# A change to a kernel

A Trainium2 kernel in raw Bass. Each change is traced through the code before it is run; then its result is given, and at the end why.

## The inputs

From the reference program:

~~~python
D_MODEL = 1024
BATCH = 1
SEQ = 512
DEPTH = 2
MEM_LEN = 256
HEAD_DIM = 64
N_SB_HEADS = 12
N_MEM_HEADS = 4
DIL_GROUPS = ((128, 1), (512, 4), (2048, 16))
HEADS_PER_GROUP = 4
N_DIL_HEADS = HEADS_PER_GROUP * len(DIL_GROUPS)
SB_WIDTH = N_SB_HEADS * HEAD_DIM
MEM_WIDTH = N_MEM_HEADS * HEAD_DIM
DIL_WIDTH = N_DIL_HEADS * HEAD_DIM
D_FF = 2816
CONV_WIDTH = 3
Q_BLOCK = 128
N_A_LAYERS = DEPTH // 2
N_B_LAYERS = DEPTH - N_A_LAYERS
EPS = 1e-6
ALIBI_MAX_BIAS = 8.0
kernel_name = "yoco_stickbreaking_dilated_hybrid"
_drawn_inputs = setup_inputs
def setup_inputs(seed: int = 0) -> dict:
    key = jax.random.key(seed)
    ks = jax.random.split(key, 24)
    def w(k, shape, fan_in):
        return jax.random.normal(k, shape, jnp.float32) * fan_in ** -0.5
    def gain(k, shape):
        return 1.0 + 0.02 * jax.random.normal(k, shape, jnp.float32)
    na, nb = N_A_LAYERS, N_B_LAYERS
    return {
        'x': jax.random.normal(ks[0], (BATCH, SEQ, D_MODEL), jnp.float32),
        'mem': jax.random.normal(ks[1], (BATCH, MEM_LEN, D_MODEL), jnp.float32),
        'a_norm_attn': gain(ks[2], (na, D_MODEL)),
        'a_w_in': w(ks[3], (na, D_MODEL, 3 * SB_WIDTH + MEM_WIDTH), D_MODEL),
        'a_w_out': w(ks[4], (na, SB_WIDTH + MEM_WIDTH, D_MODEL), SB_WIDTH + MEM_WIDTH),
        'a_norm_mem': gain(ks[5], (na, D_MODEL)),
        'a_w_mem_kv': w(ks[6], (na, D_MODEL, 2 * MEM_WIDTH), D_MODEL),
        'a_norm_ffn': gain(ks[7], (na, D_MODEL)),
        'a_ffn_up': w(ks[8], (na, D_MODEL, 2 * D_FF), D_MODEL),
        'a_ffn_conv': w(ks[9], (na, CONV_WIDTH, 2 * D_FF), CONV_WIDTH),
        'a_ffn_down': w(ks[10], (na, D_FF, D_MODEL), D_FF),
        'kv_norm': gain(ks[11], (D_MODEL,)),
        'w_kv_shared': w(ks[12], (D_MODEL, 2 * DIL_WIDTH), D_MODEL),
        'b_norm_attn': gain(ks[13], (nb, D_MODEL)),
        'b_w_in': w(ks[14], (nb, D_MODEL, DIL_WIDTH + MEM_WIDTH), D_MODEL),
        'b_w_out': w(ks[15], (nb, DIL_WIDTH + MEM_WIDTH, D_MODEL), DIL_WIDTH + MEM_WIDTH),
        'b_norm_mem': gain(ks[16], (nb, D_MODEL)),
        'b_w_mem_kv': w(ks[17], (nb, D_MODEL, 2 * MEM_WIDTH), D_MODEL),
        'b_norm_ffn': gain(ks[18], (nb, D_MODEL)),
        'b_ffn_up': w(ks[19], (nb, D_MODEL, 2 * D_FF), D_MODEL),
        'b_ffn_conv': w(ks[20], (nb, CONV_WIDTH, 2 * D_FF), CONV_WIDTH),
        'b_ffn_down': w(ks[21], (nb, D_FF, D_MODEL), D_FF),
        'final_norm': gain(ks[22], (D_MODEL,)),
    }
def setup_inputs(seed=0):
    import zlib
    import numpy as np
    out = dict(_drawn_inputs(seed))
    spreads = {}
    factors = {'a_norm_attn': 3.927,
     'a_norm_mem': 8.0,
     'a_norm_ffn': 3.849,
     'kv_norm': 8.0,
     'b_norm_attn': 8.0,
     'b_norm_mem': 8.0,
     'b_norm_ffn': 4.824,
     'final_norm': 2.828}
    for name, (base, spread) in spreads.items():
        noise = np.random.default_rng([zlib.crc32(name.encode()), seed]).standard_normal(out[name].shape)
        drawn = base * np.exp(spread * noise) if base else spread * noise
        out[name] = __import__('jax').numpy.asarray(drawn.astype(out[name].dtype))
    for name, factor in factors.items():
        out[name] = (out[name] * factor).astype(out[name].dtype)
    return out
~~~

## The kernel

This version passes the check below. Parts that the changes do not touch are left out, as marked.

~~~python
from contextlib import ExitStack
import numpy as np
import concourse.bass as bass
from concourse import mybir
F32 = mybir.dt.float32
F32R = mybir.dt.float32r
ALU = mybir.AluOpType
ACT = mybir.ActivationFunctionType
AX_X = mybir.AxisListType.X
P = 128
T = 512
D = 1024
KT = D // P
# ... lines 14 to 16 left out
PAIRS = 6
# ... lines 18 to 25 left out
SPLIT = 2
# ... lines 27 to 31 left out
N_OUTA = 28
# ... lines 33 to 65 left out
def build(nc, x, mem, a_norm_attn, a_w_in, a_w_out, a_norm_mem, a_w_mem_kv, a_norm_ffn, a_ffn_up, a_ffn_conv,
# ... lines 67 to 69 left out
    with ctx:
        def sb(name, shape, dt=F32):
            return ctx.enter_context(nc.sbuf_tensor(name, shape, dt))
        def sem(name):
            return ctx.enter_context(nc.semaphore(name))
        cs = sb("cs", [P, C_ALL - CS_FROM])
        cr = sb("cr", [P, C_R], F32R)
        hT = sb("hT", [P, KT, T])
# ... lines 78 to 80 left out
        w_hi = sb("w_hi", [P, SPLIT, D], F32R)
        w_lo = sb("w_lo", [P, SPLIT, D], F32R)
# ... lines 83 to 91 left out
        banks = [ctx.enter_context(nc.psum_tensor(f"bank{i}", [P, T], F32)) for i in range(8)]
# ... lines 93 to 103 left out
        oT_hi = ar[:, 0:4096].rearrange("p (k t) -> p k t", k=KT)
        oT_lo = ar[:, 4096:8192].rearrange("p (k t) -> p k t", k=KT)
# ... lines 106 to 160 left out
        ld_cst, ld_mem, ld_x, ld_g, ld_cw = (sem(n) for n in ("ld_cst", "ld_mem", "ld_x", "ld_g", "ld_cw"))
        raw_full = [sem(f"raw_full{i}") for i in range(RAW)]
        hi_done, lo_done = sem("hi_done"), sem("lo_done")
        tile_done = sem("tile_done")
        evicted = sem("evicted")
        cr_ready, tab_tr, tab_ready = sem("cr_ready"), sem("tab_tr"), sem("tab_ready")
        m_sq, m_var, m_exp, m_norm, m_tr, ym_hi, ym_lo = (sem(n) for n in ("m_sq", "m_var", "m_exp", "m_norm", "m_tr", "ym_hi", "ym_lo"))
        x_tr, h_ready, yhi, ylo, sq_done, ss_add = (sem(n) for n in ("x_tr", "h_ready", "yhi", "ylo", "sq_done", "ss_add"))
        ss_done, r_guess, r_ready = sem("ss_done"), sem("r_guess"), sem("r_ready")
        act_self, dve_self = sem("act_self"), sem("dve_self")
        kq_f, kq_hi, kq_lo = sem("kq_f"), sem("kq_hi"), sem("kq_lo")
        km_hi = sem("km_hi")
        vt_ready, vt_tr, v_hi, v_lo = sem("vt_ready"), sem("vt_tr"), sem("v_hi"), sem("v_lo")
        vv_zero = sem("vv_zero")
        ms_done, mmx, mexp, mpn, mt_done, mpt_hi, mpt_lo, mav, mo_hi, mo_ev = (sem(n) for n in (
            "ms_done", "mmx", "mexp", "mpn", "mt_done", "mpt_hi", "mpt_lo", "mav", "mo_hi", "mo_ev"))
        z_done, ln_done, sp_max, sp_acc, sp_hi, sp_lo, cum_done, w_exp, wt_hi, wt_lo, av_done, o_hi, o_ev = (sem(n) for n in (
            "z_done", "ln_done", "sp_max", "sp_acc", "sp_hi", "sp_lo", "cum_done", "w_exp", "wt_hi", "wt_lo", "av_done",
            "o_hi", "o_ev"))
        f_done = sem("f_done")
        tap_done, conv_half, conv_done, silu_done, prod_done, act_hi_done, act_lo_done, down_done = (sem(n) for n in (
            "tap_done", "conv_half", "conv_done", "silu_done", "prod_done", "act_hi_done", "act_lo_done", "down_done"))
        sc_done, bmax, bexp, co_gather, co_diff, co_exp, co_spread, co_back, scaled, bt_done, pt_hi, pt_lo, bav = (
# ... lines 184 to 189 stand in the diff
        selfcount = {"act": 0, "dve": 0}
        def tokens(ap, residues):
            return ap.rearrange("p (i r) -> p r i", r=4) if residues else by_tile(ap)
        def by_tile(ap):
            return ap.rearrange("p (r i) -> p r i", r=4)
        def ev_count(n):
            return n + 1 if n < N_DNA else n + 1 - 22
        UP = 6
        U = UP * PAIRS
        UNIT = [(3, 2), (1,), (0,)]
        def unit(u):
            j, i = divmod(u, UP)
            blocks = UNIT[i // 2]
            return j, i % 2, blocks, sum(T - P * a for a in blocks)
# ... lines 204 to 215 left out
        ATT_FILL = [(24 + 4 * t, 28 + 4 * t) if t < UP * (PAIRS - 1) else None for t in range(U + 5)]
        MEM_FILL.append(None)
        def finished(fill, n0=N_ATA):
            return [n0 + s // 8 for s in range(*fill) if s % 8 == 7] if fill else []
# ... lines 220 to 235 left out
        OUT_KS_B = [[0, 2, 4, 6], [7, 1, 3, 5]]
# ... lines 237 to 239 left out
        SEQ_B = [("P", 0, 0, 0, 5),
# ... lines 241 to 249 left out
                 ("T", 0, 0), ("T", 0, 1), ("W", 0, 2), ("W", 0, 3), ("P", 3, 2, 3, 6),
                 ("A", 0, 0), ("T", 0, 2), ("P", 3, 2, 6, 8), ("A", 0, 1), ("T", 0, 3), ("P", 4, 0, 0, 3),
                 ("A", 0, 2), ("P", 4, 0, 3, 5), ("A", 0, 3), ("W", 0, 4), ("W", 0, 5),
                 ("S", 3), ("P", 4, 0, 5, 8), ("V", 3), ("P", 4, 1, 0, 5),
                 ("T", 0, 4), ("T", 0, 5), ("W", 0, 6), ("W", 0, 7), ("P", 4, 1, 5, 8), ("P", 5, 0, 0, 1),
                 ("A", 0, 4), ("T", 0, 6), ("P", 5, 0, 1, 4), ("A", 0, 5), ("T", 0, 7), ("P", 5, 0, 4, 8),
# ... lines 256 to 258 left out
        SEQ_B += [("T", 1, 0), ("T", 1, 1), ("W", 1, 2), ("W", 1, 3)] + outs(3)
        for b in range(8):
            SEQ_B += [("A", 1, b)] + ([("T", 1, b + 2)] if b < 6 else []) + ([("W", 1, b + 4)] if b < 4 else []) + \
                ([("V", 5)] if b == 2 else []) + outs(3 if b < 7 else 0)
        SEQ_B += [("O", q, k) for q in (KT, KT + 1) for k in (7, 1, 3)] + [("O", KT, 5), ("O", KT + 1, 5)]
        SEQ_B += [("O", q, k) for q in range(KT + 2, 2 * KT) for k in OUT_KS_B[1]]
        def nb(jj, s):
# ... lines 266 to 276 stand in the diff
        def pair_v_bank(j):
            return banks[(N_ATA + 3 * j + 2) % 2][:].rearrange("p (k f) -> p k f", k=TT)
        def mem_value(n):
            return 2 * (n // 4) + n % 4 - 2
# ... lines 281 to 285 left out
        h_nat = hT[:].rearrange("p k t -> p (k t)").rearrange("p (t d) -> p t d", t=TT)
# ... lines 287 to 294 left out
        def half(hf):
            return slice(T * hf, T * (hf + 1))
# ... lines 297 to 305 left out
        def out_views(jp, b):
# ... lines 307 to 310 left out
            if g == 0:
                return oT_hi[a, j, :], oT_lo[a, j, :], OB[0:DH, :], hd
            hi, lo = (t[a, j, :].rearrange("p (i r) -> p i r", r=4) for t in (oT_hi, oT_lo))
            return hi, lo, OB[0:DH, :].rearrange("p (r i) -> p i r", r=4), hd
        def cols(w, c):
            return w[:, c:c + P].rearrange("(k p) f -> p k f", p=P)
        def tile_source(n):
            if n < N_QMA:
                return cols((a_w_mem_kv, b_w_mem_kv)[n // 4][0], P * (n % 4))
            if n < N_ATA:
                return cols(a_w_in[0], 3 * SBW + P * (n - N_QMA))
            if n < N_OUTA:
# ... lines 323 to 329 stand in the diff
                j, s = B_TILES[n - N_ATB]
                j = B_ORDER[j]
                return (cols(w_kv_shared, P * j), cols(b_w_in[0], P * j), cols(w_kv_shared, SBW + P * j))[s]
            u, e = divmod(n - N_OUTB, KT // 2)
# ... lines 334 to 394 left out
        def _(pool):
            def squares(e):
                for k in range(KT):
# ... lines 398 to 407 left out
                    else:
                        ins = nc.gpsimd.tensor_tensor(ss[:], ss[:], sq[:, k % 2, :], ALU.add)
# ... lines 410 to 413 left out
            for t in range(U + 4):
                if t >= 4:
# ... lines 416 to 420 left out
                    nc.gpsimd.tensor_scalar(ww[:, u % 2, 0, 0:n], wf[:, u % 2, 0:n], 1.0, 0.0,
                                            ALU.mult, ALU.add).then_inc(wt_hi, 1)
                if 1 <= t <= U:
# ... lines 424 to 432 left out
                    if blocks[0] == 3:
                        added += 1
                        nc.gpsimd.tensor_tensor(f[:, 2 * P:3 * P], f[:, 2 * P:3 * P], f[:, 0:P], ALU.add).then_inc(sp_acc, 1)
                        pool.wait_ge(sp_acc, added)
                    elif blocks[0] == 1:
                        added += 1
                        nc.gpsimd.tensor_tensor(f[:, P:3 * P], f[:, P:3 * P], sp_f32(u - 2)[:, P:3 * P],
                                                ALU.add).then_inc(sp_acc, 1)
                        pool.wait_ge(sp_acc, added)
                    nc.gpsimd.tensor_scalar(spb[:, 0, o:o + n], f, 1.0, 0.0, ALU.mult, ALU.add).then_inc(sp_hi, 1)
# ... lines 443 to 446 left out
        def _(act):
            def link(ins):
                selfcount["act"] += 1
                ins.then_inc(act_self, 1)
                act.wait_ge(act_self, selfcount["act"])
            def ring(n, m=None, turn=0):
                m = n if m is None else m
                act.wait_ge(raw_full[m % RAW], turn * 32 + 16 * (m // RAW + 1))
                if m >= SPLIT:
                    act.wait_ge(tile_done, n - (SPLIT - 1))
                nc.scalar.activation(w_hi[:, m % SPLIT, :], raw[:, m % RAW, :], ACT.Copy).then_inc(hi_done, 1)
            def absorb(e, k):
                c = 8 * e + k
                act.wait_ge(h_ready, c + 1)
                g = (G_A, G_FA, G_B, G_FB)[e]
                nc.scalar.activation(y_hi[:, k, :], hT[:, k, :], ACT.Copy, scale=gain(g, k)).then_inc(yhi, 1)
                if c >= 2:
                    act.wait_ge(ss_add, c - 1)
                nc.scalar.activation(sq[:, k % 2, :], hT[:, k, :], ACT.Square).then_inc(sq_done, 1)
# ... lines 466 to 520 left out
            def mem_o_high(i):
# ... lines 522 to 524 left out
                nc.scalar.activation(oT_hi[r:r + DH, 6 + m // 2, :], OB[0:DH, :], ACT.Copy).then_inc(mo_hi, 1)
# ... lines 526 to 532 left out
            def pair_v_high(j):
                if j >= 2:
                    act.wait_ge(av_done, UP * (j - 1))
                v_high(4 + j, vv_heads(j, 0), by_head(pair_v_bank(j)))
            def fill_events(fill):
                for n in finished(fill):
                    j, s = divmod(n - N_ATA, 3)
                    ring(n + 2)
                    if s < 2:
                        if j >= 2:
                            act.wait_ge(z_done, UP * (j - 1))
                        qk_high(2 + 2 * j + s, qk[:, j % 2, s, 0, :])
            ring(N_QMA + 2)
# ... lines 546 to 548 left out
            ring(N_QMA + 3)
            qk_high(1, qm[:, 0, 1, :])
            for g in range(6):
                mem_slot(0, g)
# ... lines 553 to 558 stand in the diff
                    n = unit(u)[3]
                    act.wait_ge(z_done, u + 1)
                    if u >= 2:
                        act.wait_ge(sp_max, u - 1)
                    e = ze[:, u % 2, 0:n]
                    link(nc.scalar.activation(e, ZB[u % 5][:, 0:n], ACT.Abs))
                    link(nc.scalar.activation(e, e, ACT.Exp, scale=-1.0))
# ... lines 566 to 570 left out
                    if u >= 2:
                        act.wait_ge(wt_lo, u - 1)
                    nc.scalar.activation(wf[:, u % 2, 0:n], ZB[u % 5][:, 0:n], ACT.Exp).then_inc(w_exp, 1)
# ... lines 574 to 586 stand in the diff
                    act.wait_ge(evicted, n + 1 - 22 * l)
                    nc.scalar.activation(cb[:, m % 2, :], ub[:, m % 2, :], ACT.Copy, scale=f).then_inc(tap_done, 1)
                def pair(q, n, m, turn, fa, fg):
# ... lines 590 to 608 left out
                for j in range(2, 6):
                    ring(n_dn + j)
                with act.Fori(0, 2) as i:
                    for j in range(6):
                        ring(i * 6 + (n_dn + 6 + j), n_dn + 6 + j, i)
                for i in range(DX):
                    n = n_dn + DK + i
                    act.wait_ge(raw_full[n % RAW], 16 * (n // RAW + 1))
                    act.wait_ge(tile_done, n_dn + 2 * i + 2)
                    nc.scalar.activation(wx_hi[:, i, :], raw[:, n % RAW, :], ACT.Copy).then_inc(hi_done, 1)
                if l == 0:
                    for n in (N_QMB, N_QMB + 1):
                        act.wait_ge(raw_full[n % RAW], 16 * (n // RAW + 1))
                        act.wait_ge(tile_done, n_dn + DK + n % SPLIT - 1)
                        nc.scalar.activation(w_hi[:, n % SPLIT, :], raw[:, n % RAW, :], ACT.Copy).then_inc(hi_done, 1)
                    for what, k in Y_B:
                        if what == "y":
                            absorb(2, k)
                        else:
                            nc.scalar.activation(ykv_hi[:, k, :], hT[:, k, :], ACT.Copy,
# ... lines 629 to 696 left out
        def _(dve):
            def link(ins):
                selfcount["dve"] += 1
                ins.then_inc(dve_self, 1)
                dve.wait_ge(dve_self, selfcount["dve"])
            def ring(n, m=None):
                m = n if m is None else m
                dve.wait_ge(hi_done, n + 1)
                nc.vector.tensor_tensor(w_lo[:, m % SPLIT, :], raw[:, m % RAW, :], w_hi[:, m % SPLIT, :].bitcast(F32),
                                        ALU.subtract).then_inc(lo_done, 1)
            def absorb_low(e, k):
                g = (G_A, G_FA, G_B, G_FB)[e]
                dve.wait_ge(yhi, y_wait(e, k))
                nc.vector.scalar_tensor_tensor(out=y_lo[:, k, :], in0=hT[:, k, :], scalar=gain(g, k),
                                               in1=y_hi[:, k, :].bitcast(F32), op0=ALU.mult,
                                               op1=ALU.subtract).then_inc(ylo, 1)
            def rms(e):
# ... lines 714 to 718 left out
                ins = nc.vector.tensor_tensor(rT[:], rT[:], sqn, ALU.mult)
# ... lines 720 to 753 left out
            def x_tile(n):
                dve.wait_ge(x_tr, n + 1)
                nc.vector.tensor_copy(hT[:, n, :], banks[4 + n % 2][:]).then_inc(h_ready, 1)
            def mem_tile(n):
                l, f = divmod(n, 4)
                if f >= 2:
                    dve.wait_ge(tile_done, n + 1)
                    if f == 3 or l == 1:
                        dve.wait_ge(vt_tr, 2 * l + f - 2)
                    nc.vector.tensor_copy(m_vT, banks[n % 2][:, 0:M]).then_inc(evicted, 1)
                else:
                    dve.wait_ge(km_hi, 2 * l + f + 1)
                    nc.vector.tensor_tensor(km[l][:, 1, f, :], banks[n % 2][:, 0:M], km[l][:, 0, f, :].bitcast(F32),
                                            ALU.subtract).then_inc(evicted, 1)
# ... lines 768 to 778 left out
            def qk_float(i, n, scale, l=0, residues=False):
                dve.wait_ge(tile_done, n + 1)
                if i:
                    dve.wait_ge(kq_lo, i)
                nc.vector.scalar_tensor_tensor(out=by_tile(qkfs[l]), in0=tokens(banks[n % 2][:], residues), scalar=scale,
                                               in1=tokens(rT[:], residues), op0=ALU.mult,
                                               op1=ALU.mult).then_inc(evicted, 1)
                dve.wait_ge(evicted, ev_count(n))
                nc.vector.engine_nop().then_inc(kq_f, 1)
# ... lines 788 to 790 left out
            def v_float(iv, n, l=0, residues=False):
                dve.wait_ge(tile_done, n + 1)
                dve.wait_ge(vt_tr, iv)
                nc.vector.tensor_tensor(by_tile(vTs[l]), tokens(banks[n % 2][:], residues), tokens(rT[:], residues),
                                        ALU.mult).then_inc(evicted, 1)
            def mem_slot(l, g):
                if g >= 2:
# ... lines 798 to 801 left out
                    nc.vector.tensor_tensor(oT_lo[r:r + DH, 6 + m // 2, :], OB[0:DH, :],
                                            oT_hi[r:r + DH, 6 + m // 2, :].bitcast(F32), ALU.subtract).then_inc(mo_ev, 1)
# ... lines 804 to 809 left out
                if g < MH:
# ... lines 811 to 817 left out
                    link(nc.vector.reciprocal(st[:, 16:20], st[:, 12:16]))
# ... lines 819 to 822 left out
            def pair_v_low(j):
                v_low(4 + j, vv_heads(j, 1), vv_heads(j, 0), by_head(pair_v_bank(j)))
                dve.wait_ge(v_lo, 4 + j + 1)
                nc.vector.engine_nop().then_inc(evicted, 1)
            def fill_events(fill):
                for n in finished(fill):
                    j, s = divmod(n - N_ATA, 3)
                    if s < 2:
                        qk_float(2 + 2 * j + s, n, (QSCALE, 1.0)[s])
                    else:
                        dve.wait_ge(tile_done, n + 1)
                        dve.wait_ge(vt_tr, 4 + j)
                        nc.vector.tensor_tensor(vTs[0], banks[n % 2][:], rT[:], ALU.mult).then_inc(vt_ready, 1)
                    ring(n + 2)
                    if s < 2:
                        qk_low(2 + 2 * j + s, qk[:, j % 2, s, 1, :], qk[:, j % 2, s, 0, :])
            ring(N_QMA + 2)
# ... lines 840 to 844 left out
            ring(N_QMA + 3)
            qk_low(1, qm[:, 1, 1, :], qm[:, 0, 1, :])
            for g in range(6):
                mem_slot(0, g)
# ... lines 849 to 854 stand in the diff
                    hp, blocks, n = unit(u)[1:]
                    dve.wait_ge(sp_hi, u + 1)
                    o = sp_at(blocks[0], hp)
# ... lines 858 to 865 left out
                if 1 <= t <= U:
# ... lines 867 to 870 left out
                        dve.wait_ge(sp_lo, u - 1)
                    nc.vector.scalar_tensor_tensor(out=sp_f32(u), in0=ZB[u % 5][:, 0:n], scalar=0.0,
                                                   in1=ze[:, u % 2, 0:n], op0=ALU.max, op1=ALU.add).then_inc(sp_max, 1)
# ... lines 874 to 893 stand in the diff
                    if m >= N_UPA + 2:
                        dve.wait_ge(tap_done, c - 1)
                    u, o = ub[:, m % 2, :], cb[:, m % 2, :]
                    nc.vector.tensor_tensor(u, banks[m % 2][:], rT[:], ALU.mult).then_inc(evicted, 1)
                    ring(n + 2, m + 2)
                    dve.wait_ge(tap_done, c + 1)
                    nc.vector.scalar_tensor_tensor(out=o[:, 1:T], in0=u[:, 0:T - 1], scalar=taps[1], in1=o[:, 1:T],
                                                   op0=ALU.mult, op1=ALU.add).then_inc(conv_half, 1)
                    dve.wait_ge(conv_half, c + 1)
                    nc.vector.scalar_tensor_tensor(out=o[:, 2:T], in0=u[:, 0:T - 2], scalar=taps[0], in1=o[:, 2:T],
                                                   op0=ALU.mult, op1=ALU.add).then_inc(conv_done, 1)
# ... lines 905 to 921 left out
                for j in range(2, 6):
                    ring(n_dn + j)
                    if l == 1:
                        dve.wait_ge(act_lo_done, 2 * FT)
                        for k in (2 * j - 4, 2 * j - 3):
                            nc.vector.transpose(h_blk[:, :, :, k, :].rearrange("p c t q -> p t c q"),
                                                hT[:, k, :].rearrange("p (t c q) -> p t c q", t=TT, c=4)).then_inc(h_tr, 1)
                with dve.Fori(0, 2) as i:
                    for j in range(6):
                        ring(i * 6 + (n_dn + 6 + j), n_dn + 6 + j)
                for i in range(DX):
                    n = n_dn + DK + i
                    dve.wait_ge(hi_done, n + 1)
                    dve.wait_ge(tile_done, n_dn + 2 * DX + 2 * i + 2)
                    nc.vector.tensor_tensor(wx_lo[:, i, :], raw[:, n % RAW, :], wx_hi[:, i, :].bitcast(F32),
                                            ALU.subtract).then_inc(lo_done, 1)
                if l == 0:
                    ring(N_QMB)
                    ring(N_QMB + 1)
                    added = 0
                    for what, k in Y_B:
                        while added < min(k + 2, KT) and what == "y":
                            if added < KT - 1:
                                dve.wait_ge(f_done, added + 1)
                            else:
                                dve.wait_ge(tile_done, n_dn + FT)
                            nc.vector.tensor_tensor(hT[:, added, :], hT[:, added, :], banks[added][:],
                                                    ALU.add).then_inc(h_ready, 1)
                            added += 1
                        dve.wait_ge(h_ready, 16 + k + 1)
                        if what == "y":
                            absorb_low(2, k)
                        else:
                            dve.wait_ge(yhi, ykv_wait(k))
# ... lines 956 to 962 stand in the diff
                qk_float(14 + f, N_QMB + f, QSCALE, 1)
                ring(N_QMB + f + 2)
                qk_low(14 + f, qmB[:, 1, f, :], qmB[:, 0, f, :], 1)
            def pair_event(jj, s, a, b):
# ... lines 967 to 974 left out
                ring(n + 2)
# ... lines 976 to 979 left out
            def scores(jj):
                jp, g = divmod(jj, 3)
                for hp in range(2):
# ... lines 983 to 990 left out
                    link(nc.vector.tensor_scalar(biasB[:, 0:width], cs[:, c:c + width], slope(h), None, ALU.mult))
                    for i, (o, w) in enumerate(score_blocks(g, hp)):
                        link(nc.vector.tensor_tensor_reduce(
                            out=scB[:, o:o + w], in0=score_bank(g, hp, i, w), in1=biasB[:, width - w:width], scale=1.0,
                            scalar=-3e38, op0=ALU.add, op1=ALU.max, accum_out=smax[:, i:i + 1]))
# ... lines 996 to 998 left out
            def coefficients(jp):
                dve.wait_ge(bexp, 24 * (jp + 1))
                dve.wait_ge(co_gather, jp + 1)
                for x, dst in ((0, nmax), (1, den)):
                    link(nc.vector.tensor_copy(dst[:, 0, :, :], TR[:, 0:16].rearrange("p (r x h) -> p x h r", r=4, x=2)[:, x]))
                link(nc.vector.tensor_tensor(nmin, nmax[:, 0], nmax[:, 1], ALU.min))
                link(nc.vector.tensor_tensor(nmin, nmin, nmax[:, 2], ALU.min))
                for g in range(3):
                    ins = nc.vector.tensor_tensor(coef[:, g], nmin, nmax[:, g], ALU.subtract)
# ... lines 1008 to 1035 left out
            def output_low(jp, b):
                if BATCHES[b][3]:
                    hi, lo, src, hd = out_views(jp, b)
                    dve.wait_ge(o_hi, PAIRS + hd + 1)
                    nc.vector.tensor_tensor(lo, src, hi.bitcast(F32), ALU.subtract).then_inc(o_ev, 1)
            def out_event(q, k):
# ... lines 1042 to 1045 left out
                if x % 2:
                    dve.wait_ge(tile_done, n + 1)
                else:
                    dve.wait_ge(o_mm, q // 2 + 1)
                if u:
                    dve.wait_ge(o_sum, q)
                nc.vector.tensor_tensor(hT[:, x, :], hT[:, x, :], banks[x % 2][:], ALU.add).then_inc(o_sum, 1)
                dve.wait_ge(o_sum, q + 1)
                if u:
                    nc.vector.engine_nop().then_inc(h_ready, 1)
                if x % 2:
                    nc.vector.engine_nop().then_inc(evicted, 1)
# ... lines 1058 to 1075 left out
            for t in range(TT):
                for hf in range(2):
                    dve.wait_ge(fin_mm, 2 * t + hf + 1)
                    nc.vector.tensor_tensor(x_nat[:, t, half(hf)], banks[2 * t + hf][:], h_nat[:, t, half(hf)],
                                            ALU.add).then_inc(fin_x, 1)
# ... lines 1081 to 1083 left out
                    if hf == 0:
                        dve.wait_ge(fin_sq, 2 * t + 1)
                        nc.vector.tensor_scalar(fin_v0[:, t:t + 1], fin_s[:, 2 * t:2 * t + 1], 1.0 / D, EPS, ALU.mult,
                                                ALU.add).then_inc(fin_var, 1)
# ... lines 1088 to 1094 left out
        def _(pe):
            mm = nc.tensor.matmul
            def steps(n, m, ks, y, y_ready=None, width=T):
# ... lines 1098 to 1105 left out
                if KT - 1 in ks:
                    last.then_inc(tile_done, 1)
            def tile(n, m, l, y, y_ready=None, width=T):
                pe.wait_ge(lo_done, n + 1)
                if m >= 2:
                    pe.wait_ge(evicted, n - 1 - 22 * l)
                steps(n, m, range(KT), y, y_ready, width)
            def sum_squares(e):
# ... lines 1114 to 1117 left out
                mm(TR[:], nones, ss[:], start=True, stop=True).then_inc(ss_done, 1)
# ... lines 1119 to 1150 left out
            def x_transposes(n):
                pe.wait_ge(ld_x, 16)
                if n >= 2:
                    pe.wait_ge(h_ready, n - 1)
# ... lines 1155 to 1174 left out
            def mem_scores(i, km, last_q):
# ... lines 1176 to 1180 left out
                for qt in range(TT):
                    o = banks[2 + qt // 2][:, M * (qt % 2):M * (qt % 2) + M]
                    for s, (a, b) in enumerate(((0, 0), (0, 1), (1, 0))):
                        last = mm(o, qms[i // MH][r:r + DH, a, f, P * qt:P * (qt + 1)], km[r:r + DH, b, f, :],
# ... lines 1185 to 1195 left out
            def mem_values(i, vm):
# ... lines 1197 to 1199 left out
                for kt in range(2):
                    pe.wait_ge(mpt_lo, 2 * i + kt + 1)
                    for s, (a, b) in enumerate(((0, 0), (0, 1), (1, 0))):
                        last = mm(OB[0:DH, :], vm[:, a, kt, DH * m:DH * (m + 1)], pmTs[i // MH][:, b, kt, :],
# ... lines 1204 to 1212 left out
            def fill(span):
# ... lines 1214 to 1216 left out
                while s < span[1]:
                    n, k = N_ATA + s // 8, s % 8
                    e = min(span[1], s - k + 8)
                    if k == 0:
                        pe.wait_ge(lo_done, n + 1)
# ... lines 1222 to 1242 stand in the diff
                n = N_OUTB + e
                ks = OUT_KS_B[u]
                if k == ks[0]:
                    pe.wait_ge(lo_done, n + 1)
                    if q < 2:
                        pe.wait_ge(evicted, ev_count(N_OUTB - 2 + q))
                    else:
                        pe.wait_ge(o_sum, q - 1)
                if k < PAIRS:
                    pe.wait_ge(o_ev, PAIRS + 2 * B_ORDER.index(k) + 2)
# ... lines 1253 to 1255 left out
                w = [t[:, n % SPLIT, c:c + P] for t in (w_hi, w_lo)]
                mm(banks[h][:], w[0], oT_hi[:, k, :], start=(k == ks[0]), stop=False)
                mm(banks[h][:], w[0], oT_lo[:, k, :], start=False, stop=False)
                last = mm(banks[h][:], w[1], oT_hi[:, k, :], start=False, stop=(k == ks[-1]))
                if k == ks[-1]:
                    last.then_inc(tile_done if h else o_mm, 1)
# ... lines 1262 to 1266 left out
            def z_scores(t):
# ... lines 1268 to 1275 left out
                if t % UP == 0:
                    pe.wait_ge(kq_lo, 2 + 2 * j + 2)
                for a in blocks:
                    for s, (b, c) in enumerate(((0, 0), (0, 1), (1, 0))):
                        for hp in range(2):
                            r = DH * hp
                            o = ZB[(t + hp) % 5][:, in_unit(a):in_unit(a) + T - P * a]
                            mm(o, qk[r:r + DH, j % 2, 1, b, P * a:P * (a + 1)], qk[r:r + DH, j % 2, 0, c, P * a:T],
                               start=(s == 0 and a == blocks[0]), stop=False, skip_group_check=True)
                for u in (t, t + 1):
                    for a in blocks:
                        last = mm(ZB[u % 5][:, in_unit(a):in_unit(a) + P], ident_r, mask_r, start=False, stop=True,
                                  skip_group_check=True)
                    last.then_inc(z_done, 1)
            def values(u):
# ... lines 1291 to 1299 left out
                for a in blocks:
                    for s, (b, c) in enumerate(((0, 0), (0, 1), (1, 0))):
                        o = in_unit(a)
                        last = mm(OB[:, P * a:T], vv[:, j % 2, b, a, DH * hp:DH * hp + P],
                                  ww[:, u % 2, c, o:o + T - P * a], start=(hp == 0 and a == 3 and s == 0),
                                  stop=(hp == 1 and a == 0 and s == 2), skip_group_check=True)
                last.then_inc(av_done, 1)
            def later_sums(u):
# ... lines 1308 to 1311 left out
                nb = T - P * later
                o = sp_at(later, hp)
                m = nones_r if blocks[0] == 0 else nst_r
                for s in range(2):
                    mm(dst[:, n - nb:n], m, spb[:, s, o:o + nb], start=False, stop=False, skip_group_check=True)
                o = sp_at(blocks[0], hp)
                for s in range(2):
                    last = mm(dst[:, 0:n], ntri_r, spb[:, s, o:o + n], start=False, stop=(s == 1), skip_group_check=True)
                last.then_inc(cum_done, 1)
# ... lines 1321 to 1327 stand in the diff
                    z_scores(t)
                if 3 <= t < U + 3:
                    later_sums(t - 3)
                for j in v_due(ATT_FILL, t):
# ... lines 1332 to 1339 stand in the diff
                with pe.Fori(0, 7) as i:
                    for j in range(6):
                        tile(i * 6 + (n_up + 2 + j), n_up + 2 + j, l, y)
                def down(k, n, m, first):
# ... lines 1344 to 1346 left out
                    for f in range(KT):
                        w = [t[:, m % SPLIT, P * f:P * (f + 1)] for t in (w_hi, w_lo)]
                        for s, (a, b) in enumerate(((w[0], act_hi), (w[0], act_lo), (w[1], act_hi))):
                            last = mm(banks[f][:], a, b[:, kk, :], start=(first and s == 0), stop=(s == 2),
                                      skip_group_check=True)
                        last.then_inc(down_done if f < KT - 1 else tile_done, 1)
                def down_last(f):
                    for i in range(DX):
# ... lines 1355 to 1359 left out
                        for s, (a, b) in enumerate(((w[0], act_hi), (w[0], act_lo), (w[1], act_hi))):
                            last = mm(banks[f][:], a, b[:, k, :], start=False, stop=(s == 2), skip_group_check=True)
                        if f == KT - 1:
                            last.then_inc(tile_done, 1)
                    if f < KT - 1:
                        last.then_inc(f_done, 1)
                def down_natural(k, n):
                    pe.wait_ge(lo_done, n + 1)
                    pe.wait_ge(act_lo_done, FT * l + k + 1)
                    for t in range(TT):
                        a_hi, a_lo = (x[:, k, P * t:P * (t + 1)] for x in (act_hi, act_lo))
                        for s, (a, w) in enumerate(((a_hi, w_hi), (a_lo, w_hi), (a_hi, w_lo))):
                            for hf in range(2):
                                last = mm(banks[2 * t + hf][:], a, w[:, n % SPLIT, half(hf)], start=(k == 0 and s == 0),
                                          stop=False, skip_group_check=True)
                    last.then_inc(tile_done, 1)
                def down_natural_last(t, hf):
                    for i in range(DX):
# ... lines 1378 to 1382 left out
                        for s, (a, w) in enumerate(((a_hi, wx_hi), (a_lo, wx_hi), (a_hi, wx_lo))):
                            last = mm(banks[2 * t + hf][:], a, w[:, i, half(hf)], start=False,
                                      stop=(i == DX - 1 and s == 2), skip_group_check=True)
                    last.then_inc(fin_mm, 1)
                pe.wait_ge(evicted, ev_count(n_dn - 1))
# ... lines 1388 to 1394 left out
                        down_last(f)
                else:
                    for k in range(DK):
# ... lines 1398 to 1407 stand in the diff
            tile(N_QMB + 1, N_QMB + 1, 1, y)
            ykv = (ykv_hi, ykv_lo)
            def pair_steps(jj, s, a, b):
                n = nb(jj, s)
                ks = range(a, b)
                if jj == 0 and s == 0:
                    pe.wait_ge(ylo, ykv_wait(max(ks)))
                if 0 in ks:
                    pe.wait_ge(lo_done, n + 1)
                    pe.wait_ge(evicted, n - 1 - 22)
                steps(n, n, ks, (ykv, y, ykv)[s])
            def scores(jj):
                jp, g = divmod(jj, 3)
# ... lines 1421 to 1427 left out
                for i in range(4):
                    for s, (a, b) in enumerate(((0, 0), (0, 1), (1, 0))):
                        for hp in range(2):
# ... lines 1431 to 1433 left out
                            last = mm(score_bank(g, hp, i, w), qkB[jj][r, 1, a, P * i:P * (i + 1)],
# ... lines 1435 to 1437 left out
            def coefficients(jp):
                pe.wait_ge(bexp, 24 * (jp + 1))
                pe.wait_ge(v_lo, (13, 15)[jp])
                for i in range(4):
                    for r in range(4):
                        last = mm(TR[32 * i:32 * (i + 1), 4 * r:4 * r + 4], ident[:, r::4], own0[:, :, :, i],
# ... lines 1444 to 1451 left out
            def batch_transposes(jp, b):
                blocks = BATCHES[b][2]
                pe.wait_ge(scaled, 24 * jp + sum(len(set(x[2] for x in t[2])) for t in BATCHES[:b + 1]))
# ... lines 1455 to 1460 left out
            def batch_values(jp, b):
# ... lines 1462 to 1465 left out
                pe.wait_ge(o_ev, PAIRS + 6 * jp + heads)
# ... lines 1467 to 1497 left out
~~~

## The check

Each version is built for the chip and then run in the instruction-level simulator with its race detector on. The run must end, and the outputs must be finite and agree with the reference within bounds. A version can fail by a data race, a semaphore race, a deadlock, NaN or inf, wrong values, a read of memory that it has not written, or a refusal by the build. The simulator fills memory that was never written with NaN and refuses most reads of bytes that still belong to an earlier tile.

## Change 1, to the kernel above

~~~diff
--- before.py
+++ after.py
@@ -184,6 +184,7 @@
             sem(n) for n in ("sc_done", "bmax", "bexp", "co_gather", "co_diff", "co_exp", "co_spread", "co_back",
                              "scaled", "bt_done", "pt_hi", "pt_lo", "bav"))
         o_mm, o_sum = sem("o_mm"), sem("o_sum")
+        oa_mm, oa_sum = sem("oa_mm"), sem("oa_sum")
         ld_gf, h_tr, h_moved = sem("ld_gf"), sem("h_tr"), sem("h_moved")
         fin_mm, fin_x, fin_var, fin_sq, fin_guess, fin_out, stored = (sem(n) for n in (
             "fin_mm", "fin_x", "fin_var", "fin_sq", "fin_guess", "fin_out", "stored"))
@@ -266,11 +267,13 @@
             return N_ATB + B_TILES.index((jj, s))
         def pt_buffer(jp, b):
             return 1 if b % 2 and not (jp and b == len(BATCHES) - 1) else 0
-        OUT_KS = [6, 7] + list(range(PAIRS))
-        OUT_FILL = [(N_OUTA + x, k) for ks in (OUT_KS[:6], OUT_KS[6:7]) for x in range(2) for k in ks]
-        OUT_PER_SLOT = (1, 1, 1, 1, 1, 1, 2, 2, 1, 1, 2)
-        OUT_SLOT = {UP * (PAIRS - 1) + i: OUT_FILL[sum(OUT_PER_SLOT[:i]):sum(OUT_PER_SLOT[:i + 1])]
+        OUT_KS_A = [[0, 1, 2, 3], [6, 7, 4, 5]]
+        ahead = [(q, k) for q in range(KT) for k in OUT_KS_A[0]]
+        OUT_PER_SLOT = (3, 3, 3, 3, 3, 3, 3, 3, 3, 3, 2)
+        OUT_SLOT = {UP * (PAIRS - 1) + i: ahead[sum(OUT_PER_SLOT[:i]):sum(OUT_PER_SLOT[:i + 1])]
                     for i in range(len(OUT_PER_SLOT))}
+        OUT_REST = [(q, k) for q in (KT, KT + 1) for k in (6, 7, 4)] + [(KT, 5), (KT + 1, 5)] + \
+            [(q, k) for q in range(KT + 2, 2 * KT) for k in OUT_KS_A[1]]
         def v_due(fills, t):
             before = fills[t - 1] if t else None
             return [(n - N_ATA) // 3 for n in finished(before) if (n - N_ATA) % 3 == 2]
@@ -323,7 +326,8 @@
                 j, s = divmod(n - N_ATA, 3)
                 return cols(a_w_in[0], SBW * s + P * j)
             if n < N_UPA:
-                return cols(a_w_out[0], P * (n - N_OUTA))
+                u, e = divmod(n - N_OUTA, KT // 2)
+                return a_w_out[0, T * u:T * (u + 1), 2 * P * e:2 * P * (e + 1)].rearrange("(k p) f -> p k f", p=P)
             if n < N_ATB:
                 return cols(b_w_in[0], SBW + P * (n - N_QMB))
             if n < N_OUTB:
@@ -553,6 +557,13 @@
                 for j in v_due(MEM_FILL, g):
                     pair_v_high(j)
                 fill_events(MEM_FILL[g])
+            def out_event_a(q, k):
+                u, x = divmod(q, KT)
+                if k == OUT_KS_A[u][-1]:
+                    if x % 2:
+                        ring(N_OUTA + q // 2 + 2)
+                    if u:
+                        absorb(1, x)
             for t in range(U + 5):
                 if 1 <= t <= U:
                     u = t - 1
@@ -574,13 +585,14 @@
                 for j in v_due(ATT_FILL, t - 1) if t else ():
                     pair_v_high(j)
                 fill_events(ATT_FILL[t])
+                for q, k in OUT_SLOT.get(t, ()):
+                    out_event_a(q, k)
                 if t >= 5 and (t - 5) % UP == UP - 1:
                     j = (t - 5) // UP
                     act.wait_ge(av_done, t - 4)
                     nc.scalar.activation(oT_hi[:, j, :], OB[:], ACT.Copy).then_inc(o_hi, 1)
-            for k in range(KT):
-                ring(N_OUTA + k + 2)
-                absorb(1, k)
+            for q, k in OUT_REST:
+                out_event_a(q, k)
             def ffn(l, n_up, n_dn):
                 def tile(c, n, m, turn, f):
                     ring(n + 2, m + 2, turn)
@@ -849,6 +861,26 @@
                 for j in v_due(MEM_FILL, g):
                     pair_v_low(j)
                 fill_events(MEM_FILL[g])
+            def out_event_a(q, k):
+                u, x = divmod(q, KT)
+                n = N_OUTA + q // 2
+                if k != OUT_KS_A[u][-1]:
+                    return
+                if x % 2:
+                    dve.wait_ge(tile_done, n + 1)
+                else:
+                    dve.wait_ge(oa_mm, q // 2 + 1)
+                if u:
+                    dve.wait_ge(oa_sum, q)
+                nc.vector.tensor_tensor(hT[:, x, :], hT[:, x, :], banks[x % 2][:], ALU.add).then_inc(oa_sum, 1)
+                dve.wait_ge(oa_sum, q + 1)
+                if u:
+                    nc.vector.engine_nop().then_inc(h_ready, 1)
+                if x % 2:
+                    nc.vector.engine_nop().then_inc(evicted, 1)
+                    ring(n + 2)
+                if u:
+                    absorb_low(1, x)
             for t in range(U + 5):
                 if 2 <= t < U + 2:
                     u = t - 2
@@ -874,20 +906,13 @@
                 for j in v_due(ATT_FILL, t - 1) if t else ():
                     pair_v_low(j)
                 fill_events(ATT_FILL[t])
+                for q, k in OUT_SLOT.get(t, ()):
+                    out_event_a(q, k)
                 if t >= 5 and (t - 5) % UP == UP - 1:
                     j = (t - 5) // UP
                     dve.wait_ge(o_hi, j + 1)
                     nc.vector.tensor_tensor(oT_lo[:, j, :], OB[:], oT_hi[:, j, :].bitcast(F32),
                                             ALU.subtract).then_inc(o_ev, 1)
-            def out_proj(e, n0):
-                for k in range(KT):
-                    n = n0 + k
-                    dve.wait_ge(tile_done, n + 1)
-                    link(nc.vector.tensor_tensor(hT[:, k, :], hT[:, k, :], banks[n % 2][:], ALU.add))
-                    nc.vector.engine_nop().then_inc(h_ready, 1)
-                    nc.vector.engine_nop().then_inc(evicted, 1)
-                    ring(n + 2)
-                    absorb_low(e, k)
             def ffn(l, n_up, n_dn):
                 def tile(c, n, m, taps):
                     dve.wait_ge(tile_done, n + 1)
@@ -956,7 +981,8 @@
                             nc.vector.scalar_tensor_tensor(out=ykv_lo[:, k, :], in0=hT[:, k, :], scalar=gain(G_KV, k),
                                                            in1=ykv_hi[:, k, :].bitcast(F32), op0=ALU.mult,
                                                            op1=ALU.subtract).then_inc(ylo, 1)
-            out_proj(1, N_OUTA)
+            for q, k in OUT_REST:
+                out_event_a(q, k)
             ffn(0, N_UPA, N_DNA)
             rms(2)
             for f in range(2):
@@ -1222,21 +1248,28 @@
                         pe.wait_ge(evicted, n - 1)
                     steps(n, n, range(k, k + e - s), y)
                     s = e
-            def out_step(n, k):
-                ks = OUT_KS
+            def out_step_a(q, k):
+                u, x = divmod(q, KT)
+                e, h = divmod(q, 2)
+                n = N_OUTA + e
+                ks = OUT_KS_A[u]
                 if k == ks[0]:
                     pe.wait_ge(lo_done, n + 1)
-                    pe.wait_ge(evicted, n - 1)
+                    if q < 2:
+                        pe.wait_ge(evicted, ev_count(N_OUTA - 2 + q))
+                    else:
+                        pe.wait_ge(oa_sum, q - 1)
                 if k < PAIRS:
                     pe.wait_ge(o_ev, k + 1)
                 else:
                     pe.wait_ge(mo_ev, MH)
-                w = [t[:, n % SPLIT, P * k:P * (k + 1)] for t in (w_hi, w_lo)]
-                mm(banks[n % 2][:], w[0], oT_hi[:, k, :], start=(k == ks[0]), stop=False)
-                mm(banks[n % 2][:], w[0], oT_lo[:, k, :], start=False, stop=False)
-                last = mm(banks[n % 2][:], w[1], oT_hi[:, k, :], start=False, stop=(k == ks[-1]))
+                c = P * (k % 4 * 2 + h)
+                w = [t[:, n % SPLIT, c:c + P] for t in (w_hi, w_lo)]
+                mm(banks[h][:], w[0], oT_hi[:, k, :], start=(k == ks[0]), stop=False)
+                mm(banks[h][:], w[0], oT_lo[:, k, :], start=False, stop=False)
+                last = mm(banks[h][:], w[1], oT_hi[:, k, :], start=False, stop=(k == ks[-1]))
                 if k == ks[-1]:
-                    last.then_inc(tile_done, 1)
+                    last.then_inc(tile_done if h else oa_mm, 1)
             def out_step_b(q, k):
                 u, x = divmod(q, KT)
                 e, h = divmod(q, 2)
@@ -1321,7 +1354,7 @@
             for t in range(U + 5):
                 fill(ATT_FILL[t])
                 for n, k in OUT_SLOT.get(t, ()):
-                    out_step(n, k)
+                    out_step_a(n, k)
                 if 5 <= t < U + 5:
                     values(t - 5)
                 if t < U and t % 2 == 0:
@@ -1332,8 +1365,7 @@
                     v_transpose(4 + j, TT)
             def ffn(l, n_up, n_dn):
                 e = 2 * l + 1
-                if l:
-                    pe.wait_ge(o_sum, 2 * KT - 1)
+                pe.wait_ge(o_sum if l else oa_sum, 2 * KT - 1)
                 tile(n_up, n_up, l, y, lambda k: pe.wait_ge(ylo, y_wait(e, k)))
                 sum_squares(e)
                 tile(n_up + 1, n_up + 1, l, y)
@@ -1398,10 +1430,8 @@
                         down_natural(k, n_dn + k)
                     for q in range(2 * TT):
                         down_natural_last(*divmod(q, 2))
-            for x in range(KT):
-                for k in OUT_KS:
-                    if (N_OUTA + x, k) not in OUT_FILL:
-                        out_step(N_OUTA + x, k)
+            for q, k in OUT_REST:
+                out_step_a(q, k)
             ffn(0, N_UPA, N_DNA)
             tile(N_QMB, N_QMB, 1, y, lambda k: pe.wait_ge(ylo, y_wait(2, k)))
             sum_squares(2)
~~~

### Trace

1. The diff, in order.
   - New semaphores `oa_mm`, `oa_sum`.
   - `OUT_KS`/`OUT_FILL` become `OUT_KS_A`, `ahead`, a new `OUT_PER_SLOT`, and `OUT_REST`. Work items are now `(q, k)` with q = 0..15.
   - `tile_source` for tiles 28..35: a [128, 4, 256] block of `a_w_out` instead of [128, 8, 128].
   - ACT: `out_event_a`, called in the slots and for `OUT_REST`; the `ring`/`absorb(1, k)` loop goes.
   - DVE: `out_event_a` adds banks 0/1 into `hT`; `out_proj` goes.
   - PE: `out_step_a` replaces `out_step`; banks 0/1, `w_hi`, `w_lo`, `oT_hi`, `oT_lo`.
   - PE `ffn`: waits on `oa_sum` for layer 0. The tail loop runs over `OUT_REST`.

2. Semaphores. One each from PE (`oa_mm`) and DVE (`oa_sum`). No other engine increments them, and nothing printed clears them. The Trainium skill's overview gives 256 per core; the visible list has 101, under half of the 256 on the core, of which some are reserved. Closed.

3. Schedule arithmetic. `N_OUTA` = 28, so `N_ATA` = 10 (18 attention tiles), `N_QMA` = 8 and `N_UPA` = 36. `U` = 36 and t runs 0..40. `ahead` has 8·4 = 32 items; `OUT_PER_SLOT` sums to 10·3+2 = 32 over t = 30..40. `OUT_REST` holds 6+2+6·4 = 32 items, which is 8 values of q times 4. All 64 products are present once.

4. Weight layout. Tile n = 28+e, with u = e//4: rows 512u onward and columns 256(e%4) onward. The flattened column of row block k and half h is 256(k%4)+128h, and `c = P * (k % 4 * 2 + h)` gives it. For k = 6: 6%4 = 2, rows 512+256 = 768, the start of the memory part, which `oT_hi[.., 6 + m // 2, ..]` holds. For q = 11: u = 1, x = 3, e = 5, h = 1; tile 33 has u = 1, columns 256..511, half 1 is 384..511, which is block 3. Correct. The block has 1024 elements per partition, as before. The loader's destination view is left out; its handling of the new shape cannot be seen.

5. First trips, PE. At t = 30: (0,0), (0,1), (0,2) into bank 0. Does bank 0 still hold tile 26? `pe.wait_ge(evicted, ev_count(N_OUTA - 2 + q))` is 27, and tile 26 is the 27th eviction. Its last fill step is at t = 27 and DVE evicts it in `fill_events` there. At t = 31: (0,3), (1,0), (1,1). (1,0) waits `evicted` 28, which is tile 27 in bank 1; that bank is also `pair_v_bank(5)`, since (10+15+2)%2 = 1. The increment comes in `pair_v_low(5)` after `v_lo`, so the transposes have been read. Bank reuse closes.

6. Does the wait at t = 31 deadlock, having moved there from t = 36? Tile 27 ends at t = 29, PE transposes it at t = 30 (`v_due(ATT_FILL, t)`), and ACT and DVE handle it at t = 31. `pair_v_high(5)` needs `av_done` 24, which is `values(23)` at PE t = 28. ACT's score work at t = 31 is u = 30, with `z_done` from PE t = 30. DVE reaches `pair_v_low(5)` before its own `out_event_a` calls. The event (0,3) needs only `oa_mm` 1, from the PE item ahead of the blocked (1,0). Some waits in these trips are left out, but slots sit directly after `fill` on PE and after `fill_events` on ACT and DVE, so the cross-engine shape matches that of the fills. No printed line forms a cycle.

7. Operand readiness in the slots. Only k = 0..3 is used, needing at most `o_ev` 4. The copy for pair j follows at t = 10+6j, so pair 3 finishes at t = 28, before (0,3) at t = 31. Pairs 4 and 5 are written at t = 34 and 40 in other `oT` rows. Closed.

8. Middle and last slot trips.
   - (2,0), item 8, t = 32: tile 29 split by `ring(29)` at t = 29; `oa_sum` 1 from q = 0 at t = 31.
   - (4,0), item 16, t = 35: tile 30 from the q = 1 event at t = 32; `oa_sum` 3 from q = 2, item 11, t = 33.
   - (6,0), item 24, t = 38: tile 31 from q = 3 at t = 35; `oa_sum` 5 from q = 4, item 19, t = 36.
   - (7,0), item 28, t = 39: `oa_sum` 6 from q = 5, item 23, t = 37.
   
   Each supplier lies in an earlier trip.

9. Is a split slot overwritten while the second half uses it? `ring(30)` waits `tile_done` 29. That count comes only from h = 1 (`tile_done if h else oa_mm`), whose last matmul follows q = 0's; the skill says matmuls complete in program order. So both readers of tile 28 are done. Rings 30..37 come from q = 1, 3, .. 15, the same eight tiles as before, with one `evicted` each.

10. `OUT_REST`. (8,6): tile 32 comes from the q = 5 event; `oa_sum` 7 means bank 0 was evicted from q = 6. (9,6): `oa_sum` 8 frees bank 1. Then (8,5) and (9,5) need `o_ev` 6. The two open groups sit in different banks, and the PSUM page confines a start flag's clear to one bank, so neither clears the other. `oa_mm` after q = 8 is 5 and DVE waits `q // 2 + 1` = 5; `tile_done` after q = 9 is 33 = n+1. Last, q = 15: tile 35, `tile_done` 36, DVE waits 36. `k % 4` ordering with `ks[0]` = 6 and `ks[-1]` = 5 gives start and stop once each.

11. `hT` now changes from t = 31. Is the old value still needed? Printed readers are `absorb(0, ..)` and `absorb_low(0, ..)`, which made `y` before the attention tiles; the fills read `y`, not `hT`. The second add of block x waits `oa_sum` ≥ q, so it follows the first add's write. The skill warns that a same-engine read-after-write on DVE needs a semaphore; `dve.wait_ge(oa_sum, q + 1)` supplies it, and also precedes the `h_ready` and `evicted` nops. DVE reading one PSUM tensor and one SBUF tensor is legal.

12. `absorb(1, x)` order. ACT waits `h_ready` 9+x; increments arrive only for u = 1, after the earlier eight. At odd x, ACT runs `ring` first while DVE increments `h_ready` before its own `ring`, so neither waits backward. Is `y_hi` overwritten too early? The first `h_ready` follows q = 8's k = 5, which needs `o_ev` 6, so all attention work is over, as with the old tile 28. The remaining out steps read `oT`, not `y`.

13. Handover to the FFN. Tile 36 goes to bank 0 and its own wait is `evicted` 35, which the q = 13 event meets. Bank 0 was last used by q = 14, so that wait alone is too early. `pe.wait_ge(o_sum if l else oa_sum, 2 * KT - 1)` requires 15 adds, q = 0..14. Tile 37 in bank 1 waits `evicted` 36, from q = 15. Closed.

14. Removed names: the printed uses of `OUT_KS`, `OUT_FILL`, `out_step` and `out_proj` are all replaced. Removing `link` calls is safe because `selfcount` is counted at build.

15. Nothing printed fails. The riskiest new access is tile 36 entering bank 0 behind q = 14, closed by the `oa_sum` 15 wait; next is (1,0) at t = 31, closed by `evicted` 28. What remains uncertain is the unseen loader view and unseen attention waits. The forecast is that the version passes.

Verdict before the run: it passes the check (chance of passing: 88 in 100).

### Result

The version passed the check.

## Why change 1 passed

A near version deadlocked:

~~~text
DeadlockException: Deadlock detected!
simulate(): machine quiescent with 7 timeline(s) still parked — deadlock:
  Core 0: DVE waits for PE, PE waits for DVE.
  The program has branches, so an instruction said to be still to come may never run.
  Core 0: DVE is stuck at I-3169 (EventSemaphore, just before kernel.py:875): oa_mm (Sem189) is 4 and must be >= 5. PE I-6546 (Matmult, kernel.py:1270) would add 1, but comes 12 instructions after I-6531, where PE is stuck; 3 more instructions would add to it.
[cut]
~~~

From that version to this one:

~~~diff
--- before.py
+++ after.py
@@ -270,5 +270,5 @@
         OUT_KS_A = [[0, 1, 2, 3], [6, 7, 4, 5]]
         ahead = [(q, k) for q in range(KT) for k in OUT_KS_A[0]]
-        OUT_PER_SLOT = (3, 3, 3, 3, 3, 3, 3, 3, 2, 2, 2, 2)
+        OUT_PER_SLOT = (3, 3, 3, 3, 3, 3, 3, 3, 3, 3, 2)
         OUT_SLOT = {UP * (PAIRS - 1) + i: ahead[sum(OUT_PER_SLOT[:i]):sum(OUT_PER_SLOT[:i + 1])]
                     for i in range(len(OUT_PER_SLOT))}
~~~

The easiest place to break was the slot table. `OUT_SLOT` starts at `UP * (PAIRS - 1)` = 30, while `for t in range(U + 5)` ends at t = 40, so it serves eleven slots. `OUT_REST` starts at q = 8, so nothing recovers a skipped item. `OUT_PER_SLOT = (3, 3, 3, 3, 3, 3, 3, 3, 3, 3, 2)` has eleven entries summing to 32, so all of `ahead` is issued.

The near version has twelve entries, also summing to 32. The first eleven cover 30; the last two items, (7, 2) and (7, 3), are keyed to t = 41, which no engine visits. Bank 1's group for q = 7 never finishes, and its DVE add never runs.

PE then issues (8, 6), (8, 7), (8, 4) and reaches (9, 6), where `pe.wait_ge(oa_sum, q - 1)` wants 8 but only 7 adds exist. DVE has moved on to (8, 5) and wants `oa_mm` 5. The message shows exactly 4, from q = 0, 2, 4, 6, with I-6546 behind I-6531 where PE is stuck. That I-6531 is this `oa_sum` wait is likely; the message does not name its semaphore. The three further adders match q = 10, 12, 14. The deciding rule, that a slot outside the loop is never issued, comes from the code.

The trace in hindsight. The forecast was right. Step 3 decided it: "t runs 0..40", eleven entries, sum 32 over t = 30..40, then 32 items in `OUT_REST`. Those numbers recount correctly and exclude the near version's loss of (7, 2) and (7, 3). Step 10 gives the waits that would then stick: `oa_sum` 8 at (9, 6), `oa_mm` 5 for q = 8. Step 15 named the tile 36 handover as the riskiest access and did not list the slot table, which step 3 had already closed.



Step 4's loader view, step 6's attention waits and step 11's placing of `absorb(0, ..)` rested on left-out lines. The pass settles these for the simulator; a chip run was not run.

To carry over. When work items are spread over loop slots by a hand-written count table, check that the number of entries fits the trips remaining in the loop as well as that the counts sum to the items.
